# A change to a kernel

A Trainium2 kernel in raw Bass. Each change is traced through the code before it is run; then its result is given, and at the end why.

## The inputs

From the reference program:

~~~python
D_MODEL = 1024
BATCH = 1
SEQ = 512
DEPTH = 1
D_MIX = D_MODEL
GLA_HEADS = 4
GLA_DV = D_MIX // 2 // GLA_HEADS
GLA_DK = GLA_DV // 2
GLA_LOWRANK = 16
GLA_TAU = 16.0
GLA_CHUNK = 64
SWA_HEADS = 8
SWA_KV_HEADS = 2
SWA_HD = (D_MIX - GLA_HEADS * GLA_DV) // SWA_HEADS
SWA_WINDOW = 128
D_FF = 2816
CONV_K = 3
EPS = 1e-6
GLA_Q = GLA_HEADS * GLA_DK
GLA_K = GLA_HEADS * GLA_DK
GLA_V = GLA_HEADS * GLA_DV
GLA_R = GLA_HEADS * GLA_DV
SWA_Q = SWA_HEADS * SWA_HD
SWA_K = SWA_KV_HEADS * SWA_HD
SWA_V = SWA_KV_HEADS * SWA_HD
SPLITS = (GLA_Q, GLA_K, GLA_V, GLA_R, GLA_LOWRANK, SWA_Q, SWA_K, SWA_V)
P_IN = sum(SPLITS)
DEPTH_2 = 2
HEAD_DIM = 64
FOX_HEADS = 8
NSA_HEADS = 8
NSA_KV_GROUPS = 2
NSA_GROUP_SIZE = NSA_HEADS // NSA_KV_GROUPS
CMP_BLOCK = 32
CMP_STRIDE = 16
SLC_BLOCK = 64
N_SELECT = 16
WINDOW = 512
Q_BLOCK = 128
POOL_WINDOWS = (2, 4, 8, 16)
POOL_GROUP = D_MODEL // len(POOL_WINDOWS)
FFN_HIDDEN = -(-8 * D_MODEL // (3 * 256)) * 256
RMS_EPS = 1e-6
BIG = 1e30
def setup_inputs(seed=0):
    out = dict(first_inputs(seed))
    for name, value in second_inputs(seed + 1).items():
        if name != "x":
            out[name + "_2"] = value
    return out
def setup_inputs(seed=0):
    import zlib
    import numpy as np
    out = dict(_drawn_inputs(seed))
    spreads = {}
    factors = {'b_alpha': 2.935,
     'gla_norm': 5.276,
     'q_norm': 8.0,
     'k_norm': 8.0,
     'sinks': 33.816,
     'ffn_norm': 3.578,
     'conv_b': 3.412,
     'nsa_cmp_pe_2': 6.157,
     'pool_scale_2': 3.695}
    for name, (base, spread) in spreads.items():
        noise = np.random.default_rng([zlib.crc32(name.encode()), seed]).standard_normal(out[name].shape)
        drawn = base * np.exp(spread * noise) if base else spread * noise
        out[name] = __import__('jax').numpy.asarray(drawn.astype(out[name].dtype))
    for name, factor in factors.items():
        out[name] = (out[name] * factor).astype(out[name].dtype)
    return out
~~~

## The kernel

This version passes the check below. Parts that the changes do not touch are left out, as marked.

~~~python
import numpy as np
import concourse.bass as bass
from concourse import mybir
from contextlib import ExitStack
P = 128
S = 512
D = 1024
KD = D // P
FF = 2816
KF = FF // P
WU = 8
EPS = 1e-6
HD = 64
CHUNK = 64
NCH = S // CHUNK
NB = S // P
NCMP = 31
BIG = 1e33
NHEADS = 8
SLOPE = [2.0 ** -(h + 1) for h in range(NHEADS)]
NPOOL, MAXW = 4, 16
GW = D // NPOOL
RAW, SPL = 4, 2
PHASES = [("in_a", 19), ("out_a", 8), ("up_a", 44), ("down_a", 22), ("in_b", 23), ("out_b", 8),
          ("up_b0", 44), ("down_b0", 22), ("pool", 2), ("up_b1", 44), ("down_b1", 22)]
FIRST, COUNT, ORDER = {}, {}, [p[0] for p in PHASES]
_n = 0
for _name, _c in PHASES:
    FIRST[_name], COUNT[_name] = _n, _c
    _n += _c
DOWN_END = {(KF * (m + 1) - 1) // WU: m for m in range(KD)}
DOWN_INNER = [m for m in range(KD) if KF * (m + 1) % WU]
DOWN_BASE = {"down_a": 0, "down_b0": len(DOWN_INNER), "down_b1": 2 * len(DOWN_INNER)}
FLOW = [("norm", 0), ("gemm", "in_a"), ("mix_a", 0), ("gemm", "out_a"), ("norm", 1), ("gemm", "up_a"),
        ("gemm", "down_a"), ("norm", 2), ("gemm", "in_b"), ("mix_b", 0), ("gemm", "out_b"), ("post", 3),
        ("norm", 4), ("gemm", "up_b0"), ("gemm", "down_b0"), ("post", 5), ("norm", 6), ("gemm", "pool"),
        ("post", 7), ("norm", 8), ("gemm", "up_b1"), ("gemm", "down_b1"), ("post", 9)]
GAIN = {0: "mix_norm", 1: "ffn_norm", 2: "g00", 3: "g01", 4: "g02", 5: "g03", 6: "g10", 7: "g11",
        8: "g12", 9: "g13"}
STREAMED = {1: "out_a", 2: "down_a", 3: "out_b", 5: "down_b0", 7: "pool", 9: "down_b1"}
BOUNDARY = [0, 4, 6, 8]
APPLIED = [0, 1, 2, 4, 6, 8]
POSTS = [3, 5, 7, 9]
XMODE = ("out_a", "down_a")
VEC = {}
# ... lines 46 to 51 left out
NVEC = _c
def build(nc, xT, vecs, conv, sinks, w_alpha2, pe, cmp_w1, cmp_w2, weights, yT, flow=FLOW):
    f32, f32r, bf16 = mybir.dt.float32, mybir.dt.float32r, mybir.dt.bfloat16
    ALU, ACT, AX = mybir.AluOpType, mybir.ActivationFunctionType, mybir.AxisListType
# ... lines 56 to 59 left out
    with ctx:
        def sb(name, shape, dt=f32, where=ctx):
            return where.enter_context(nc.sbuf_tensor(name, shape, dt))
        def sem(name):
            return ctx.enter_context(nc.semaphore(name))
# ... lines 65 to 70 left out
        rstd = sb("rstd", [P, S])
# ... lines 72 to 149 left out
        ps = ctx.enter_context(nc.psum_tensor("ps", [P, 8, S], f32))
        raw_ready = [sem(f"raw_ready{i}") for i in range(RAW)]
        hi_done, lo_done, unit_done = sem("hi_done"), sem("lo_done"), sem("unit_done")
        down_done = sem("down_done")
        evac = {p: sem(f"evac_{p}") for p in names}
# ... lines 155 to 157 left out
        hid = {k: sem("hidden_" + k) for k in ("tap2", "tap1", "tap0", "silu", "prod", "ahi", "alo")}
# ... lines 159 to 166 left out
        A = {k: sem("a_" + k) for k in (
# ... lines 168 to 171 left out
        B = {}
        if has_b:
            B = {k: sem("b_" + k) for k in (
# ... lines 175 to 178 left out
        BANK_MS = 4
        LN_EXP = "natural_log_exp_and_others"
        RSTD_OF = {"in_a": 0, "up_a": 1, "in_b": 2, "up_b0": 4, "pool": 6, "up_b1": 8}
        POOL_BANK, MEAN_BANK = [0, 2, 5, 0], [4, 7, 2, 3, 5, 6, 0, 1]
        if flow[-1][0] == "post":
            final_sem, final_count = x_done, 8 * (POSTS.index(flow[-1][1]) + 1)
        else:
            final_sem, final_count = evac[names[-1]], 8
        mix_unit = FIRST["in_b"]
        def units(eng, first, last, peel, step):
            for u in range(first, min(peel, last)):
                step(u, 0)
            first = max(first, peel)
            loops = (last - first) // 4
            if loops >= 2:
                with eng.Fori(0, loops) as i:
                    for u in range(first, first + 4):
                        step(u, i)
                first += 4 * loops
            for u in range(first, last):
                step(u, 0)
        def tile(buf, t):
            return buf[:, bass.ds(t * S, S)]
        def col(name, t=0):
            return vec[:, VEC[name] + t:VEC[name] + t + 1]
        def peel_of(p):
            return COUNT[p] if p[:4] == "down" else 4
        ITEMS_A = [(t, half, b) for t in range(4) for half in range(2) for b in range(NB)]
        ITEMS_B = [(br, t, half, b) for t in range(4) for half in range(2) for b in range(NB)
                   for br in ("slc", "win")]
        ITEMS_B += [("fox", t, half, b) for t in range(4) for half in range(2) for b in range(NB)]
        ZSQ, ZSK, ZSV, ZLR, ZGK, ZGQ, ZGV, ZGR = 0, 4, 5, 6, 7, 9, 11, 15
        ALONE = {"in_a": 6, "in_b": 11}
        LEAD = {"in_a": 20, "in_b": 16}
        LOOPED = {"in_a": 92, "in_b": 96}
        SPREAD = {"in_a": 34, "in_b": 86}
        NORMS_SWA = [4, 7, 10, 13, 16, 20]
        AFTER_SWA = [92, 100, 102, 104]
        BESIDE_B = [3, 2, 1, 0]
        def blocks_by(p, s):
            if p == "in_b":
                weight = [BESIDE_B[item[3]] for item in ITEMS_B[0:SPREAD[p]]]
                done = sum(weight[0:s + 1]) if s >= 0 else 0
                return LEAD[p] + (LOOPED[p] - LEAD[p]) * done // sum(weight)
            return min(LOOPED[p], LEAD[p] - (-(LOOPED[p] - LEAD[p]) * (s + 1) // SPREAD[p]))
        def finished_at(p, s):
            a = ALONE[p]
            return range(a + blocks_by(p, s - 1) // 8, a + blocks_by(p, s) // 8)
        GLA_LOGIT, GLA_KDT, GLA_SCORE, GLA_GVT = [0, 2], [9, 11], [13, 15, 17, 19], [21, 23, 25, 27]
        GLA_BANK = [4, 5, 7, 3]
        ZQ, ZKC, ZVC, ZKS, ZVS, ZKW, ZVW, ZFV, ZFQ, ZFK = 1, 5, 6, 7, 8, 9, 10, 11, 15, 19
        ZV = [ZVS, ZVW, ZFV, ZFV + 1, ZFV + 2, ZFV + 3]
        ZNC = [ZKC, ZVC, ZVS, ZVW, ZFV, ZFV + 1, ZFV + 2, ZFV + 3]
        GROUPS_B = [("nsa", t, half) for t in range(4) for half in range(2)] + [("fox", t, 0) for t in range(4)]
        NSA_KC, NSA_VC, NSA_CS, FOX_V = 1, [3, 5], [7, 9], [11, 13, 15, 17]
        NSA_CT, CT_HEADS = [18, 19, 22, 23, 26, 27, 30, 31], [0, 4, 1, 5, 2, 6, 3, 7]
        FOX_NC = [33 + 2 * h for h in range(NHEADS)]
        STORED = [(4 + t, ZQ + t) for t in range(4)] + [(t, ZFQ + t) for t in range(2)]
        SPLIT_AT = [88, 89, 89, 90, 90, 91]
        N_ITEMS_B = len(ITEMS_B)
        block = ctx.enter_context(nc.Block())
        @block.sync
        def _(sp):
            for p in names:
                n0 = FIRST[p]
                def load(u, i, p=p, n0=n0):
                    n = n0 + u
                    if n >= RAW:
                        sp.wait_ge(lo_done, n - RAW + 1 + 4 * i)
                    sp.dma_start(raw[n % RAW][:, :],
                                 weights[p][bass.ds(u + 4 * i, 1), :, :].rearrange("a p c -> (a p) c")
                                 ).then_inc(raw_ready[n % RAW], 16)
                    if n == 0:
                        for m in range(1, KD, 2):
                            sp.dma_start(x[:, m * S:m * S + S], xT[:, m * S:m * S + S]).then_inc(ld_x[m], 16)
                units(sp, 0, COUNT[p], 4, load)
            for m in range(KD):
                sp.wait_ge(final_sem, final_count - KD + m + 1)
                sp.dma_start(yT[:, m * S:m * S + S], x[:, m * S:m * S + S]).then_inc(stored, 16)
            sp.wait_ge(stored, 16 * KD)
        @block.gpsimd
        def _(pool):
            pool.dma_start(convw[:, :], conv).then_inc(ld_vec, 16)
# ... lines 262 to 264 left out
            def fill(ins):
                n_filled[0] += 1
                ins.then_inc(filled, 1)
                pool.wait_ge(filled, n_filled[0])
            def select(out, pattern, base, chan, op, value):
                return pool.affine_select(out=out, in_=out, compare_op=op, fill=value, base=base,
                                          pattern=pattern, channel_multiplier=chan)
# ... lines 272 to 292 left out
            if has_b:
                pool.wait_ge(unit_done, mix_unit + 1)
                for half in range(2):
                    rows = slice(HD * half, HD * half + HD)
# ... lines 297 to 313 left out
            if "pool" in names:
                pool.wait_ge(unit_done, FIRST["down_b0"] + COUNT["down_b0"])
                for g in range(NPOOL):
                    w = 2 << g
                    fill(pool.memset(band[:, 2 * g:2 * g + 2, :], 1.0 / w))
                    fill(pool.tensor_copy(band[:, 2 * g + 1, 0:w - 1], invc[:, 0:w - 1]))
                    pair = band[:, 2 * g:2 * g + 2, :]
                    fill(select(pair, [[0, 2], [-1, P]], w - 1, 1, ALU.is_ge, 0.0))
                    fill(pool.memset(spill[:, g, :], 1.0 / w))
                    fill(select(spill[:, g, :], [[-1, MAXW]], w - 1 - P, 1, ALU.is_ge, 0.0))
                fill(select(band[:, :, :], [[0, 2 * NPOOL], [1, P]], 0, -1, ALU.is_ge, 0.0))
                pool.tensor_tensor(band[:, :, :], band[:, :, :],
                                   ident[:, :].rearrange("p (a t) -> p a t", a=1).broadcast_to([P, 2 * NPOOL, P]),
                                   ALU.subtract).then_inc(B["band"], 1)
        @block.scalar
        def _(act):
            def split_hi(n, i):
                act.wait_ge(raw_ready[n % RAW], 16 * (n // RAW + 1 + i))
                if n >= SPL:
                    act.wait_ge(unit_done, n - SPL + 1 + 4 * i)
                act.activation(whi[n % SPL][:, :], raw[n % RAW][:, :], ACT.Copy).then_inc(hi_done, 1)
            def evacuate(p, u, i):
                n = FIRST[p] + u
                if p[:2] == "in":
                    return
                if p[:2] == "up":
                    if u % 2:
                        hidden(p, u, i)
                elif p[:4] == "down":
                    if u in DOWN_END:
                        m = DOWN_END[u]
                        if m in DOWN_INNER:
                            act.wait_ge(down_done, DOWN_BASE[p] + DOWN_INNER.index(m) + 1)
                        else:
                            act.wait_ge(unit_done, n + 1)
                        normalized(p, m, m % 4, None)
                elif p[:3] == "out":
                    act.wait_ge(unit_done, n + 1)
                    normalized(p, u, u % 4, None)
            def normalized(p, m, bank, scale):
                if p in XMODE:
                    act.wait_ge(evac[p], m + 1)
                if m >= 2:
                    act.wait_ge(sq_used, sq_base[p] + m - 1)
                src = tile(x, m) if p in XMODE else ps[:, bank, :]
                scale = 1.0 if scale is None else scale
                act.activation(sq[:, m % 2, :], src, ACT.Square, scale=scale).then_inc(sq_ready, 1)
                if p not in XMODE:
                    act.activation(tile(mt, m), ps[:, bank, :], ACT.Copy, scale=scale).then_inc(evac[p], 1)
                if p == "down_a":
                    act.activation(tile(hhi, m), tile(x, m), ACT.Copy, scale=col(GAIN[2], m)).then_inc(h_hi, 1)
            def hidden(p, u, i):
                k, f, fi = hid, u // 2, 2 * i
                done = pair_base[p] + f + fi
                if f >= 1 or p != "up_a":
                    act.wait_ge(k["prod"], done)
                if p == "up_a":
                    for s in range(2):
                        c = f + s * KF
                        act.wait_ge(evac[p], u + s + 4 * i)
                        act.activation(cvt[:, s, :], pre[:, s, :], ACT.Identity,
                                       bias=convw[:, bass.ds(3 * 2 * KF + c + fi, 1)],
                                       scale=convw[:, bass.ds(2 * 2 * KF + c + fi, 1)]).then_inc(k["tap2"], 1)
                    act.wait_ge(k["tap0"], 2 * f + 1 + 2 * fi)
                    act.activation(sil[:, :], cvt[:, 0, :], ACT.Silu).then_inc(k["silu"], 1)
                else:
                    act.wait_ge(evac[p], u + 4 * i)
                    act.activation(sil[:, :], pre[:, 0, :], ACT.Silu).then_inc(k["silu"], 1)
                act.wait_ge(k["prod"], done + 1)
                act.activation(tile(ahi, f + fi), gated[:, :], ACT.Copy).then_inc(k["ahi"], 1)
            def gemm(p):
                n0, count = FIRST[p], ALONE.get(p, COUNT[p])
                if p[:2] == "up":
                    act.preload_act_table(ACT.Silu)
                if p[:4] == "down":
                    act.preload_act_table_set(LN_EXP)
                def step(u, i):
                    split_hi(n0 + u, i)
                    evacuate(p, u - 2, i)
                units(act, 2, count, peel_of(p), step)
                for k in range(2):
                    evacuate(p, count - 2 + k, 0)
                    n = n0 + count + k
                    if n < n_units:
                        split_hi(n, 0)
            def beside(p, u):
                n = FIRST[p] + u + 2
                if n < n_units:
                    split_hi(n, 0)
            def statistics(e):
                act.wait_ge(ms_ready, e + 1)
                act.activation(rstd[:, :], ps[:, BANK_MS, :], ACT.Ln, bias=epsc[:, 0:1]).then_inc(rstd_ln, 1)
                act.wait_ge(rstd_ln, e + 1)
                act.activation(rstd[:, :], rstd[:, :], ACT.Exp, scale=-0.5).then_inc(rstd_ready, 1)
            def norm(e):
                for m in range(KD if e != 2 else 0):
# ... lines 410 to 423 left out
            def mix_a():
# ... lines 425 to 427 left out
                for j in range(6):
                    if j < 5:
                        act.wait_ge(evac[p], ZSQ + j + 1)
                        if j >= 2:
                            act.wait_ge(A["nms"], j - 1)
# ... lines 433 to 516 left out
                for t in range(4):
                    act.wait_ge(A["oc"], t + 1)
                    act.activation(tile(hhi, 4 + t), tile(za, ZSQ + t), ACT.Copy).then_inc(A["ohi"], 1)
                act.wait_ge(evac[p], COUNT[p])
                for h in range(4):
                    act.activation(tile(za, ZGR + h), tile(za, ZGR + h), ACT.Silu).then_inc(A["sig"], 1)
# ... lines 523 to 525 left out
            def mix_b():
# ... lines 527 to 545 left out
                act.preload_act_table(ACT.Gelu_apprx_tanh)
                act.wait_ge(B["hid"], 2)
                for kv in range(2):
                    act.activation(glu[:, 32 * kv:32 * kv + NCMP], ps[:, 3, 32 * kv:32 * kv + NCMP],
# ... lines 550 to 552 left out
                for s in range(N_ITEMS_B + 6):
# ... lines 554 to 601 left out
                    for k, (row, t) in enumerate(STORED):
                        if SPLIT_AT[k] == s:
                            act.wait_ge(unit_done, FIRST[p] + COUNT[p])
                            act.wait_ge(B["oc"], k + 1)
                            act.activation(tile(hhi, row), tile(zb, t), ACT.Copy).then_inc(B["ohi"], 1)
                    for u in finished_at(p, s):
                        beside(p, u)
            def pool_layer():
# ... lines 610 to 613 left out
                for g in range(NPOOL):
                    if g % 2:
                        act.wait_ge(unit_done, FIRST[p] + g // 2 + 1)
                    else:
                        act.wait_ge(B["z"], g // 2 + 1)
# ... lines 619 to 639 left out
                    pool_layer()
                elif kind == "gemm":
                    gemm(what)
                elif kind == "post":
                    statistics(what)
                elif kind == "mix_a":
                    mix_a()
                elif kind == "mix_b":
                    mix_b()
        @block.vector
        def _(dve):
            def split_lo(n, i):
                dve.wait_ge(hi_done, n + 1 + 4 * i)
                dve.tensor_tensor(wlo[n % SPL][:, :], raw[n % RAW][:, :], whi[n % SPL][:, :].bitcast(f32),
                                  ALU.subtract).then_inc(lo_done, 1)
            def summed(p, m):
                dve.wait_ge(sq_ready, sq_base[p] + m + 1)
                if m >= 1:
                    dve.wait_ge(sq_used, sq_base[p] + m)
                dve.tensor_tensor(sumsq[:, :], sumsq[:, :], sq[:, m % 2, :], ALU.add).then_inc(sq_used, 1)
            def residual(p, m, bank):
                if p in XMODE:
                    dve.tensor_tensor(tile(x, m), ps[:, bank, :], tile(x, m), ALU.add).then_inc(evac[p], 1)
                summed(p, m)
                if p == "down_a":
                    lower(2, 8 * APPLIED.index(2), m)
            def evacuate(p, u, i):
                n = FIRST[p] + u
                if p[:2] == "in":
                    z = za if p == "in_a" else zb
                    if u == 0:
                        dve.wait_ge(rstd_ready, RSTD_OF[p] + 1)
                    dve.wait_ge(unit_done, n + 1 + 4 * i)
                    bank = u % 4 if u < ALONE.get(p, COUNT[p]) else 6
                    dve.tensor_tensor(tile(z, u + 4 * i), ps[:, bank, :], rstd[:, :], ALU.mult
                                      ).then_inc(evac[p], 1)
                elif p[:2] == "up":
                    hidden(p, u, i)
                elif p[:4] == "down":
                    if u in DOWN_END:
                        m = DOWN_END[u]
                        if m in DOWN_INNER:
                            dve.wait_ge(down_done, DOWN_BASE[p] + DOWN_INNER.index(m) + 1)
                        else:
                            dve.wait_ge(unit_done, n + 1)
                        residual(p, m, m % 4)
                elif p[:3] == "out":
                    dve.wait_ge(unit_done, n + 1)
                    residual(p, u, u % 4)
            def hidden(p, u, i):
                k, f, fi = hid, u // 2, 2 * i
                done = pair_base[p] + f + fi
                if u == 0:
                    dve.wait_ge(rstd_ready, RSTD_OF[p] + 1)
                if u % 2 == 0 and f >= 1 and p != "up_a":
                    dve.wait_ge(k["silu"], done)
                if p == "up_a" and f >= 1:
                    dve.wait_ge(k["tap2"], u - 1 + 4 * i)
                dve.wait_ge(unit_done, FIRST[p] + u + 1 + 4 * i)
                dve.tensor_tensor(pre[:, u % 2, :], ps[:, u % 4, :], rstd[:, :], ALU.mult).then_inc(evac[p], 1)
                if u % 2 == 0:
                    return
                if p == "up_a":
                    for s in range(2):
                        c = f + s * KF
                        dve.wait_ge(k["tap2"], 2 * f + s + 1 + 2 * fi)
                        dve.scalar_tensor_tensor(out=cvt[:, s, 1:S], in0=pre[:, s, 0:S - 1],
                                                 scalar=convw[:, bass.ds(2 * KF + c + fi, 1)],
                                                 in1=cvt[:, s, 1:S], op0=ALU.mult, op1=ALU.add
                                                 ).then_inc(k["tap1"], 1)
                        dve.wait_ge(k["tap1"], 2 * f + s + 1 + 2 * fi)
                        dve.scalar_tensor_tensor(out=cvt[:, s, 2:S], in0=pre[:, s, 0:S - 2],
                                                 scalar=convw[:, bass.ds(c + fi, 1)],
                                                 in1=cvt[:, s, 2:S], op0=ALU.mult, op1=ALU.add
                                                 ).then_inc(k["tap0"], 1)
                    dve.wait_ge(k["tap0"], 2 * f + 2 + 2 * fi)
                    other = cvt[:, 1, :]
                else:
                    dve.wait_ge(evac[p], u + 1 + 4 * i)
                    other = pre[:, 1, :]
                dve.wait_ge(k["silu"], done + 1)
                if f >= 1 or p != "up_a":
                    dve.wait_ge(k["alo"], done)
                dve.tensor_tensor(gated[:, :], other, sil[:, :], ALU.mult).then_inc(k["prod"], 1)
                dve.wait_ge(k["ahi"], done + 1)
                dve.tensor_tensor(tile(alo, f + fi), gated[:, :], tile(ahi, f + fi).bitcast(f32),
                                  ALU.subtract).then_inc(k["alo"], 1)
            def gemm(p):
                n0, count = FIRST[p], ALONE.get(p, COUNT[p])
                if p in sq_base:
                    clear_sum(p)
                def step(u, i):
                    split_lo(n0 + u, i)
                    evacuate(p, u - 2, i)
                units(dve, 2, count, peel_of(p), step)
                for k in range(2):
                    evacuate(p, count - 2 + k, 0)
                    n = n0 + count + k
                    if n < n_units:
                        split_lo(n, 0)
            def clear_sum(p):
                e = next(e for e, q in STREAMED.items() if q == p)
                dve.memset(sumsq[:, :], 0.0).then_inc(zeroed, 1)
                dve.wait_ge(zeroed, sorted(STREAMED).index(e) + 1)
            def beside(p, u):
                evacuate(p, u, 0)
                n = FIRST[p] + u + 2
                if n < n_units:
                    split_lo(n, 0)
            def norm(e):
                if e == 0:
                    dve.wait_ge(ld_gain, 16)
                if e - 1 not in POSTS and e != 2:
                    for m in range(KD):
                        lower(e, 8 * APPLIED.index(e), m)
                if e == 0:
                    split_lo(1, 0)
            def lower(e, base, m):
                dve.wait_ge(h_hi, base + m + 1)
                dve.scalar_tensor_tensor(out=tile(hlo, m), in0=tile(x, m), scalar=col(GAIN[e], m),
                                         in1=tile(hhi, m).bitcast(f32), op0=ALU.mult, op1=ALU.subtract
                                         ).then_inc(h_lo, 1)
            def post(e):
# ... lines 763 to 765 left out
                for m in range(KD + 1):
                    if m < KD:
                        dve.scalar_tensor_tensor(out=tile(mt, m), in0=tile(mt, m), scalar=col(GAIN[e], m),
                                                 in1=rstd[:, :], op0=ALU.mult, op1=ALU.mult).then_inc(post_done, 1)
                    if m >= 1 and split:
                        lower(e + 1, 8 * APPLIED.index(e + 1), m - 1)
# ... lines 772 to 774 left out
            def mix_a():
                p = "in_a"
                for j in range(5):
                    dve.wait_ge(A["nrstd"], j + 1)
                    dve.wait_ge(evac[p], ZSQ + j + 1)
                    dve.scalar_tensor_tensor(out=tile(za, ZSQ + j), in0=tile(za, ZSQ + j),
                                             scalar=col("q_norm" if j < 4 else "k_norm"), in1=rst2[:, j % 2, :],
                                             op0=ALU.mult, op1=ALU.mult).then_inc(A["nq"], 1)
                    if j in (1, 3):
                        beside(p, ALONE[p] + j // 2)
                dve.wait_ge(ld_vec, 48)
                dve.tensor_scalar(nsink[:, :], sink[:, :], -1.0, None, ALU.mult).then_inc(A["nsink"], 1)
                dve.wait_ge(A["bias"], NHEADS)
                dve.wait_ge(A["nsink"], 1)
                dve.wait_ge(A["nq"], 5)
                for s in range(len(ITEMS_A) + 6):
# ... lines 791 to 814 left out
                    if t >= 0 and s % 8 == 3:
# ... lines 816 to 819 left out
                        for half in range(2):
# ... lines 821 to 823 left out
                            dve.tensor_tensor(view[0], view[1],
                                              fcA[:, c:c + 4].rearrange("p (b d) -> p b d", d=1)
                                              .broadcast_to([P, NB, HD]), ALU.mult).then_inc(A["swon"], 1)
                    if s in GLA_LOGIT:
                        t = GLA_LOGIT.index(s)
# ... lines 829 to 847 left out
                    if s == 7:
                        dve.wait_ge(A["ed"], 1)
                        dve.wait_ge(evac[p], ZGK + 2)
                        dve.tensor_tensor(kd[:, :], gk, kd[:, :], ALU.mult).then_inc(A["kd"], 1)
                    if s == 8:
                        dve.wait_ge(A["enb"], 1)
                        dve.wait_ge(A["kd"], 1)
                        dve.tensor_tensor(gk, gk, la[:, :], ALU.mult).then_inc(A["ke"], 1)
                    if s == 11:
                        dve.wait_ge(A["eb"], 1)
                        dve.wait_ge(evac[p], ZGQ + 2)
                        dve.scalar_tensor_tensor(out=gq, in0=gq, scalar=HD ** -0.5, in1=eb[:, :], op0=ALU.mult,
                                                 op1=ALU.mult).then_inc(A["qe"], 1)
                    if s - 1 in GLA_SCORE:
                        h = GLA_SCORE.index(s - 1)
                        dve.wait_ge(A["score"], h + 1)
                        dve.tensor_tensor(tile(aT, h).rearrange("p (b c) -> p b c", c=P),
                                          ps[:, 7, :].rearrange("p (b c) -> p b c", c=P),
                                          cmask[:, :].rearrange("p (b c) -> p b c", b=1).broadcast_to([P, NB, P]),
                                          ALU.mult).then_inc(A["masked"], 1)
                    for u in finished_at(p, s):
                        beside(p, u)
                dve.memset(state[:, :, 0, :], 0.0).then_inc(A["st"], 1)
                for n in range(NCH - 1):
                    for t in range(2):
# ... lines 873 to 876 left out
                        dve.scalar_tensor_tensor(out=state[:, t, n + 1, :], in0=state[:, t, n, :],
                                                 scalar=eb[:, c:c + 1],
                                                 in1=ps[:, 2 * t + n % 2, (n // 2) * P:(n // 2) * P + P],
                                                 op0=ALU.mult, op1=ALU.add).then_inc(A["st"], 1)
                beside(p, 17)
                for h in range(4):
# ... lines 883 to 885 left out
                    dve.scalar_tensor_tensor(out=tile(aT, h), in0=ps[:, GLA_BANK[h], :], scalar=col("gla_norm"),
                                             in1=rst2[:, h % 2, :], op0=ALU.mult, op1=ALU.mult).then_inc(A["on"], 1)
                for t in range(4):
                    dve.wait_ge(A["ohi"], t + 1)
                    dve.tensor_tensor(tile(hlo, 4 + t), tile(za, ZSQ + t), tile(hhi, 4 + t).bitcast(f32),
                                      ALU.subtract).then_inc(A["olo"], 1)
                for h in range(5):
                    if h < 4:
                        dve.wait_ge(A["on"], h + 1)
                        dve.wait_ge(A["sig"], h + 1)
                        dve.tensor_tensor(tile(aT, h), tile(aT, h), tile(za, ZGR + h), ALU.mult).then_inc(A["og"], 1)
                    if h:
                        dve.wait_ge(A["ohi"], 4 + h)
                        dve.tensor_tensor(tile(hlo, h - 1), tile(aT, h - 1), tile(hhi, h - 1).bitcast(f32),
                                          ALU.subtract).then_inc(A["olo"], 1)
            def mix_b():
                p = "in_b"
                dve.wait_ge(evac[p], ALONE[p])
                dve.tensor_scalar(sq[0:8, 0, :], zb[0:8, 0:S], vec[0:8, VEC["b_f"]:VEC["b_f"] + 1], None, ALU.add
                                  ).then_inc(B["fz"], 1)
# ... lines 906 to 923 left out
                dve.tensor_tensor_scan(sq[0:8, 2, :], invc[0:8, 0:1].broadcast_to([8, S]), sq[0:8, 0, :], 0.0,
                                       ALU.mult, ALU.add).then_inc(B["fc"], 1)
                beside(p, 11)
                beside(p, 12)
# ... lines 928 to 931 left out
                def over_keys(v):
                    return v.rearrange("p (g n) -> p g n", n=1).broadcast_to([P, 32, 32])
                dve.wait_ge(const_b, 1)
                dve.wait_ge(B["bias"], NHEADS)
                dve.wait_ge(B["hid"], 2)
                for s in range(N_ITEMS_B + 6):
                    if s < N_ITEMS_B:
# ... lines 939 to 952 left out
                    if s - 1 in NSA_CS:
                        g = NSA_CS.index(s - 1)
                        dve.wait_ge(B["cs"], g + 1)
                        for k in range(4):
                            h = 4 * g + k
                            dve.scalar_tensor_tensor(out=pc4[:, h, :], in0=distC[:, :], scalar=-8 * SLOPE[h],
                                                     in1=ps[:, 7, k * P:k * P + P],
                                                     op0=ALU.mult, op1=ALU.add).then_inc(B["cb"], 1)
                    if s == 11:
                        dve.wait_ge(B["cb"], NHEADS)
# ... lines 963 to 966 left out
                    if s == 14:
                        dve.wait_ge(B["ce"], 1)
                        dve.tensor_tensor(pc4, pc4, maskC[:, :].rearrange("p (h c) -> p h c", h=1)
                                          .broadcast_to([P, NHEADS, P]), ALU.mult).then_inc(B["ck"], 1)
                    if s == 15:
                        dve.wait_ge(B["ck"], 1)
                        dve.tensor_reduce(csum, pg, AX.X, ALU.add).then_inc(B["csum"], 1)
                    if s == 16:
# ... lines 975 to 981 left out
                        cv = csum.rearrange("p (h b) -> p h b", b=NB)
                        dve.tensor_tensor(cv, cv, cg, ALU.mult).then_inc(B["cf"], 1)
                    if s == 17:
                        dve.wait_ge(B["cf"], 3)
                        dve.tensor_tensor(pg, pg, over_keys(csum), ALU.mult).then_inc(B["cp"], 1)
                    for j, (kind, t, half) in enumerate(GROUPS_B):
                        end = 8 * (j + 1)
# ... lines 989 to 1001 left out
                        if s == end + 3:
                            dve.wait_ge(B["pv"], end)
                            dve.wait_ge(B["fac"], 3 * min(j + 1, 8) + 2 * max(j - 7, 0))
                            if kind == "nsa":
# ... lines 1006 to 1008 left out
                                dve.tensor_tensor(pr, ps[:, 4 + half, :].rearrange("p (r b d) -> p r b d", r=2, b=NB),
                                                  f.rearrange("p (b r d) -> p r b d", r=2, d=1)
                                                  .broadcast_to([P, 2, NB, HD]), ALU.mult).then_inc(B["prod"], 1)
                                dve.wait_ge(B["prod"], j + 1)
                                if t and half == 0:
# ... lines 1014 to 1016 left out
                            else:
                                dve.wait_ge(B["ot"], 4 + t)
                                for half in range(2):
                                    view = [v.rearrange("p (b h d) -> p b h d", h=2, d=HD)[:, :, half, :]
                                            for v in (sq[:, 1, :], ps[:, 4 + t % 2, :])]
                                    dve.tensor_tensor(view[0], view[1],
                                                      f[:, 4 * half:4 * half + 4].rearrange("p (b d) -> p b d", d=1)
                                                      .broadcast_to([P, NB, HD]), ALU.mult).then_inc(B["on"], 1)
                        if s == end + 5 and kind == "fox" and t >= 2:
                            dve.wait_ge(B["ohi"], 4 + t + 1)
# ... lines 1027 to 1035 left out
            def pool_layer():
# ... lines 1037 to 1039 left out
                for g in range(NPOOL):
                    if g % 2:
                        dve.wait_ge(unit_done, FIRST[p] + g // 2 + 1)
                    else:
                        dve.wait_ge(B["z"], g // 2 + 1)
                    for b in range(2, NB):
                        dve.tensor_scalar(zt[:, b, g * GW:g * GW + GW],
                                          ps[:, POOL_BANK[g] + 1, (b - 2) * GW:(b - 2) * GW + GW],
                                          rcol[:, b:b + 1], None, ALU.mult).then_inc(B["zc_dve"], 1)
                    if g == 1:
                        split_lo(FIRST[p] + 2, 0)
# ... lines 1051 to 1070 left out
        def _(pe_):
            def three(out, slot, j, hi, lo, start, stop):
                wh, wl = whi[slot][:, j * P:j * P + P], wlo[slot][:, j * P:j * P + P]
                pe_.matmul(out, wh, hi, start=start, stop=False)
                pe_.matmul(out, wh, lo, start=False, stop=False)
                return pe_.matmul(out, wl, hi, start=False, stop=stop)
            def operand_ready(p, k):
                if p in RSTD_OF:
                    pe_.wait_ge(h_lo, 8 * list(RSTD_OF).index(p) + k + 1)
                else:
                    pe_.wait_ge(A["olo"] if p == "out_a" else B["olo"], k + 1)
            def block_mm(p, u, j, bank, first, last):
                return three(ps[:, bank, :], (FIRST[p] + u) % SPL, j, tile(hhi, j), tile(hlo, j), first, last)
            def beside(p, start, end):
                for g in range(start, end):
                    u, j = ALONE[p] + g // 8, g % 8
                    if j == 0:
                        pe_.wait_ge(lo_done, FIRST[p] + u + 1)
                        if u > ALONE[p]:
                            pe_.wait_ge(evac[p], u)
                    last = block_mm(p, u, j, 6, j == 0, j == 7)
                    if j == 7:
                        last.then_inc(unit_done, 1)
            def gemm(p):
                n0 = FIRST[p]
                up = {"down_a": "up_a", "down_b0": "up_b0", "down_b1": "up_b1"}.get(p)
                def step(u, i):
                    n = n0 + u
                    slot = n % SPL
                    pe_.wait_ge(lo_done, n + 1 + 4 * i)
                    if up:
                        if u == 0:
                            pe_.wait_ge(hid["alo"], pair_base[up] + KF - 1)
                        for j in range(WU):
                            m, r = (WU * u + j) // KF, (WU * u + j) % KF
                            if r == 0 and m >= 4:
                                pe_.wait_ge(evac[p], m - 3)
                            if m == 0 and r == KF - 1:
                                pe_.wait_ge(hid["alo"], pair_base[up] + KF)
                            last = three(ps[:, m % 4, :], slot, j, tile(ahi, r), tile(alo, r), r == 0, r == KF - 1)
                            if r == KF - 1 and j < WU - 1:
                                last.then_inc(down_done, 1)
                        last.then_inc(unit_done, 1)
                        return
                    if u >= 4:
                        pe_.wait_ge(evac[p], u - 3 + 4 * i)
                    e = RSTD_OF.get(p)
                    order = [4, 5, 6, 7, 0, 1, 2, 3] if p[:3] == "out" else range(KD)
                    for k, j in enumerate(order):
                        if u == 0:
                            operand_ready(p, k)
                        last = block_mm(p, u, j, u % 4, k == 0, k == KD - 1)
                        if u == 0 and e in BOUNDARY:
                            if k == KD - 1:
                                last.then_inc(unit_done, 1)
                            squares(e, k)
                    if u == 0 and e in BOUNDARY:
                        return
                    last.then_inc(unit_done, 1)
                    if u == 0 and e is not None:
                        statistics(e)
                units(pe_, 0, ALONE.get(p, COUNT[p]), peel_of(p), step)
            def statistics(e):
                if e in STREAMED:
                    pe_.wait_ge(sq_used, sq_base[STREAMED[e]] + KD)
                    pe_.matmul(ps[:, BANK_MS, :], ones[:, :], sumsq[:, :], start=True, stop=True).then_inc(ms_ready, 1)
                    return
                for m in range(KD):
                    squares(e, m)
            def squares(e, m):
                if e == 0 and m == 0:
                    pe_.wait_ge(const_0, 1)
                pe_.wait_ge(bsq_ready, 8 * BOUNDARY.index(e) + m + 1)
                last = pe_.matmul(ps[:, BANK_MS, :], ones[:, :], sq[:, m % 2, :], start=m == 0, stop=m == KD - 1)
                last.then_inc(ms_ready if m == KD - 1 else bsq_used, 1)
            def mix_a():
                p = "in_a"
                pe_.wait_ge(ld_vec, 48)
                beside(p, 0, NORMS_SWA[0])
                pe_.wait_ge(evac[p], ZSV + 1)
                for b in range(NB):
                    last = pe_.transpose(ps[:, 7, b * P:b * P + P], za[:, ZSV * S + b * P:ZSV * S + b * P + P],
# ... lines 1153 to 1165 left out
                for s in range(len(ITEMS_A) + 6):
# ... lines 1167 to 1204 left out
                    if s in GLA_LOGIT:
                        t = GLA_LOGIT.index(s)
                        pe_.wait_ge(evac[p], ZLR + 1)
                        if t:
                            pe_.wait_ge(A["logit_b"], 1)
# ... lines 1210 to 1236 left out
                    if s in GLA_GVT:
                        h = GLA_GVT.index(s)
                        pe_.wait_ge(evac[p], ZGV + h + 1)
                        if h == 0:
                            pe_.wait_ge(A["masked"], 4)
# ... lines 1242 to 1284 left out
            def mix_b():
                p = "in_b"
                def transposed(t, bank):
                    for b in range(NB):
                        c = t * S + b * P
                        last = pe_.transpose(ps[:, bank, b * P:b * P + P], zb[:, c:c + P], ident[:, :])
                    last.then_inc(B["vt"], 1)
                pe_.wait_ge(evac[p], ALONE[p])
                for j in range(2):
                    transposed(ZV[j], j)
# ... lines 1295 to 1299 left out
                for kv in range(2):
                    for l in range(32):
                        buf = tile(zb, ZKC + kv) if l < 16 else pTB[:, kv, :]
                        by = buf.rearrange("p (n l) -> p l n", l=16)
                        for g in range(2):
                            rows = slice(HD * g, HD * g + HD)
                            last = pe_.matmul(ps[rows, 3, 32 * kv:32 * kv + NCMP], cw1[rows, kv, l * HD:l * HD + HD],
                                              by[rows, l % 16, l // 16:l // 16 + NCMP], start=l == 0, stop=l == 31)
                    last.then_inc(B["hid"], 1)
                beside(p, 8, 16)
                pe_.wait_ge(B["vt_c"], 2)
                pe_.wait_ge(B["gx"], 1)
                pe_.wait_ge(B["gelu"], 2)
                for s in range(N_ITEMS_B + 6):
                    if s < N_ITEMS_B:
# ... lines 1315 to 1320 left out
                        if kind == "fox":
                            pe_.wait_ge(evac[p], ZFK + t + 1)
                        last = pe_.matmul(ps[:, s % 2, 0:w], zb[rows, q * S + b * P:q * S + b * P + P],
                                          zb[rows, k * S:k * S + w], start=True, stop=kind != "fox")
# ... lines 1325 to 1405 left out
                    if s in FOX_V:
                        j = FOX_V.index(s)
                        pe_.wait_ge(evac[p], ZFV + j + 1)
                        if j == 0:
                            pe_.wait_ge(B["cb"], 8)
# ... lines 1411 to 1491 left out
def _tiles(w, n):
    return np.ascontiguousarray(w.reshape(KD, P, n, P).transpose(2, 1, 0, 3).reshape(n, P, KD * P))
def _pairs(w, axis):
    shape = w.shape
    w = np.moveaxis(w, axis, 0)
    w = w.reshape(2, 4, HD, -1).transpose(1, 0, 2, 3).reshape(w.shape)
    return np.moveaxis(w, 0, axis).reshape(shape)
def _down(w):
    w = w.reshape(KF, P, KD, P).transpose(2, 0, 1, 3).reshape(KF, WU, P, P)
    return np.ascontiguousarray(w.transpose(0, 2, 1, 3).reshape(KF, P, WU * P))
def _up(a, b):
    return np.ascontiguousarray(np.stack([_tiles(a, KF), _tiles(b, KF)], 1).reshape(2 * KF, P, KD * P))
def _cols(v):
    return v.reshape(-1, P).T
# ... lines 1506 to 1525 left out
    weights = {
        "in_a": _tiles(in_a, 19), "out_a": _tiles(out_a, 8),
        "up_a": _up(i["w_up"][0][:, 0:FF], i["w_up"][0][:, FF:]), "down_a": _down(i["w_down"][0]),
        "in_b": _tiles(in_b, 23), "out_b": _tiles(out_b, 8),
        "up_b0": _up(i["ffn_w_gate_2"][0], i["ffn_w_up_2"][0]), "down_b0": _down(i["ffn_w_down_2"][0]),
        "pool": np.ascontiguousarray(pw.reshape(2, P, 8 * P)),
# ... lines 1532 to 1553 left out
def program(nc, arrays, flow=FLOW):
    f32 = mybir.dt.float32
    args = {k: nc.dram_tensor(k, a.shape, f32, kind="ExternalInput").ap() for k, a in arrays.items()}
    y = nc.dram_tensor("yT", (P, KD * S), f32, kind="ExternalOutput").ap()
    weights = {p: args.pop("w_" + p) for p in ORDER}
    build(nc, weights=weights, yT=y, flow=flow, **args)
def kernel(**inputs):
    import concourse.bacc as _bacc
    from concourse.bass_utils import run_bass_kernel_spmd as _run
    arrays = arrays_of({k: np.asarray(a) for k, a in inputs.items()})
    nc = _bacc.Bacc("TRN2", target_bir_lowering=False, num_devices=1)
    program(nc, arrays)
    r = _run(nc, [arrays], core_ids=[0])
    y = np.asarray(r.results[0]["yT"])
    return np.ascontiguousarray(y.reshape(P, KD, S).transpose(2, 1, 0).reshape(1, S, D))
~~~

## The check

Each version is built for the chip and then run in the instruction-level simulator with its race detector on. The run must end, and the outputs must be finite and agree with the reference within bounds. A version can fail by a data race, a semaphore race, a deadlock, NaN or inf, wrong values, a read of memory that it has not written, or a refusal by the build. The simulator fills memory that was never written with NaN and refuses most reads of bytes that still belong to an earlier tile. The race detector takes semaphore waits and drains, with what follows from them, as order. Queue order serves between TensorE's matmuls and transposes, except in the row-tile case below; on another engine it does not order a compute instruction's write after an earlier compute instruction's read, whatever the distance. It also counts as data races, when nothing orders them, two engines on one PSUM bank and 32-partition quadrant, reads included; two matmuls from different row tiles of one tiling mode into one bank and quadrant; and two Pool instructions in which different Q7 cores both read or both write the same 16 partitions, the cores being counted from each operand's start partition. A wait on an engine's compute instruction covers its earlier compute instructions. Most reads of SBUF or PSUM bytes last written under another tensor's name are refused, padding included.

## Change 1, to the kernel above

~~~diff
--- before.py
+++ after.py
@@ -20,7 +20,7 @@
 SLOPE = [2.0 ** -(h + 1) for h in range(NHEADS)]
 NPOOL, MAXW = 4, 16
 GW = D // NPOOL
-RAW, SPL = 4, 2
+RAW, SPL, LOOP = 4, 3, 12
 PHASES = [("in_a", 19), ("out_a", 8), ("up_a", 44), ("down_a", 22), ("in_b", 23), ("out_b", 8),
           ("up_b0", 44), ("down_b0", 22), ("pool", 2), ("up_b1", 44), ("down_b1", 22)]
 FIRST, COUNT, ORDER = {}, {}, [p[0] for p in PHASES]
@@ -189,12 +189,12 @@
             for u in range(first, min(peel, last)):
                 step(u, 0)
             first = max(first, peel)
-            loops = (last - first) // 4
+            loops = (last - first) // LOOP
             if loops >= 2:
                 with eng.Fori(0, loops) as i:
-                    for u in range(first, first + 4):
+                    for u in range(first, first + LOOP):
                         step(u, i)
-                first += 4 * loops
+                first += LOOP * loops
             for u in range(first, last):
                 step(u, 0)
         def tile(buf, t):
@@ -244,9 +244,9 @@
                 def load(u, i, p=p, n0=n0):
                     n = n0 + u
                     if n >= RAW:
-                        sp.wait_ge(lo_done, n - RAW + 1 + 4 * i)
+                        sp.wait_ge(lo_done, n - RAW + 1 + LOOP * i)
                     sp.dma_start(raw[n % RAW][:, :],
-                                 weights[p][bass.ds(u + 4 * i, 1), :, :].rearrange("a p c -> (a p) c")
+                                 weights[p][bass.ds(u + LOOP * i, 1), :, :].rearrange("a p c -> (a p) c")
                                  ).then_inc(raw_ready[n % RAW], 16)
                     if n == 0:
                         for m in range(1, KD, 2):
@@ -328,9 +328,9 @@
         @block.scalar
         def _(act):
             def split_hi(n, i):
-                act.wait_ge(raw_ready[n % RAW], 16 * (n // RAW + 1 + i))
+                act.wait_ge(raw_ready[n % RAW], 16 * (n // RAW + 1 + LOOP // RAW * i))
                 if n >= SPL:
-                    act.wait_ge(unit_done, n - SPL + 1 + 4 * i)
+                    act.wait_ge(unit_done, n - SPL + 1 + LOOP * i)
                 act.activation(whi[n % SPL][:, :], raw[n % RAW][:, :], ACT.Copy).then_inc(hi_done, 1)
             def evacuate(p, u, i):
                 n = FIRST[p] + u
@@ -363,21 +363,21 @@
                 if p == "down_a":
                     act.activation(tile(hhi, m), tile(x, m), ACT.Copy, scale=col(GAIN[2], m)).then_inc(h_hi, 1)
             def hidden(p, u, i):
-                k, f, fi = hid, u // 2, 2 * i
+                k, f, fi = hid, u // 2, LOOP // 2 * i
                 done = pair_base[p] + f + fi
                 if f >= 1 or p != "up_a":
                     act.wait_ge(k["prod"], done)
                 if p == "up_a":
                     for s in range(2):
                         c = f + s * KF
-                        act.wait_ge(evac[p], u + s + 4 * i)
+                        act.wait_ge(evac[p], u + s + LOOP * i)
                         act.activation(cvt[:, s, :], pre[:, s, :], ACT.Identity,
                                        bias=convw[:, bass.ds(3 * 2 * KF + c + fi, 1)],
                                        scale=convw[:, bass.ds(2 * 2 * KF + c + fi, 1)]).then_inc(k["tap2"], 1)
                     act.wait_ge(k["tap0"], 2 * f + 1 + 2 * fi)
                     act.activation(sil[:, :], cvt[:, 0, :], ACT.Silu).then_inc(k["silu"], 1)
                 else:
-                    act.wait_ge(evac[p], u + 4 * i)
+                    act.wait_ge(evac[p], u + LOOP * i)
                     act.activation(sil[:, :], pre[:, 0, :], ACT.Silu).then_inc(k["silu"], 1)
                 act.wait_ge(k["prod"], done + 1)
                 act.activation(tile(ahi, f + fi), gated[:, :], ACT.Copy).then_inc(k["ahi"], 1)
@@ -649,7 +649,7 @@
         @block.vector
         def _(dve):
             def split_lo(n, i):
-                dve.wait_ge(hi_done, n + 1 + 4 * i)
+                dve.wait_ge(hi_done, n + 1 + LOOP * i)
                 dve.tensor_tensor(wlo[n % SPL][:, :], raw[n % RAW][:, :], whi[n % SPL][:, :].bitcast(f32),
                                   ALU.subtract).then_inc(lo_done, 1)
             def summed(p, m):
@@ -669,9 +669,9 @@
                     z = za if p == "in_a" else zb
                     if u == 0:
                         dve.wait_ge(rstd_ready, RSTD_OF[p] + 1)
-                    dve.wait_ge(unit_done, n + 1 + 4 * i)
+                    dve.wait_ge(unit_done, n + 1 + LOOP * i)
                     bank = u % 4 if u < ALONE.get(p, COUNT[p]) else 6
-                    dve.tensor_tensor(tile(z, u + 4 * i), ps[:, bank, :], rstd[:, :], ALU.mult
+                    dve.tensor_tensor(tile(z, u + LOOP * i), ps[:, bank, :], rstd[:, :], ALU.mult
                                       ).then_inc(evac[p], 1)
                 elif p[:2] == "up":
                     hidden(p, u, i)
@@ -687,15 +687,15 @@
                     dve.wait_ge(unit_done, n + 1)
                     residual(p, u, u % 4)
             def hidden(p, u, i):
-                k, f, fi = hid, u // 2, 2 * i
+                k, f, fi = hid, u // 2, LOOP // 2 * i
                 done = pair_base[p] + f + fi
                 if u == 0:
                     dve.wait_ge(rstd_ready, RSTD_OF[p] + 1)
                 if u % 2 == 0 and f >= 1 and p != "up_a":
                     dve.wait_ge(k["silu"], done)
                 if p == "up_a" and f >= 1:
-                    dve.wait_ge(k["tap2"], u - 1 + 4 * i)
-                dve.wait_ge(unit_done, FIRST[p] + u + 1 + 4 * i)
+                    dve.wait_ge(k["tap2"], u - 1 + LOOP * i)
+                dve.wait_ge(unit_done, FIRST[p] + u + 1 + LOOP * i)
                 dve.tensor_tensor(pre[:, u % 2, :], ps[:, u % 4, :], rstd[:, :], ALU.mult).then_inc(evac[p], 1)
                 if u % 2 == 0:
                     return
@@ -715,7 +715,7 @@
                     dve.wait_ge(k["tap0"], 2 * f + 2 + 2 * fi)
                     other = cvt[:, 1, :]
                 else:
-                    dve.wait_ge(evac[p], u + 1 + 4 * i)
+                    dve.wait_ge(evac[p], u + 1 + LOOP * i)
                     other = pre[:, 1, :]
                 dve.wait_ge(k["silu"], done + 1)
                 if f >= 1 or p != "up_a":
@@ -1091,13 +1091,21 @@
                     last = block_mm(p, u, j, 6, j == 0, j == 7)
                     if j == 7:
                         last.then_inc(unit_done, 1)
+            def two_units(p, e):
+                for k in range(KD):
+                    operand_ready(p, k)
+                    for u in range(2):
+                        last = block_mm(p, u, k, u, k == 0, k == KD - 1)
+                        if k == KD - 1:
+                            last.then_inc(unit_done, 1)
+                    squares(e, k)
             def gemm(p):
                 n0 = FIRST[p]
                 up = {"down_a": "up_a", "down_b0": "up_b0", "down_b1": "up_b1"}.get(p)
                 def step(u, i):
                     n = n0 + u
                     slot = n % SPL
-                    pe_.wait_ge(lo_done, n + 1 + 4 * i)
+                    pe_.wait_ge(lo_done, n + 1 + LOOP * i)
                     if up:
                         if u == 0:
                             pe_.wait_ge(hid["alo"], pair_base[up] + KF - 1)
@@ -1113,8 +1121,13 @@
                         last.then_inc(unit_done, 1)
                         return
                     if u >= 4:
-                        pe_.wait_ge(evac[p], u - 3 + 4 * i)
+                        pe_.wait_ge(evac[p], u - 3 + LOOP * i)
                     e = RSTD_OF.get(p)
+                    if p in ("up_b0", "up_b1") and u < 2:
+                        if u == 0:
+                            pe_.wait_ge(lo_done, n + 2)
+                            two_units(p, e)
+                        return
                     order = [4, 5, 6, 7, 0, 1, 2, 3] if p[:3] == "out" else range(KD)
                     for k, j in enumerate(order):
                         if u == 0:
~~~

### Trace

1. The hunks, in order.
- Constants: `SPL` goes from 2 to 3 and `LOOP = 12` is new. This touches the slots `whi[n % SPL]` and `wlo[n % SPL]`.
- `units`: a trip covers 12 units instead of 4.
- SP `load`: the wait on `lo_done` and the weight row use `LOOP * i`.
- ACT `split_hi`: `raw_ready` advances by `LOOP // RAW * i`, and `unit_done` by `LOOP * i`.
- ACT `hidden`: `fi = LOOP // 2 * i`, with `evac` offsets to match.
- DVE `split_lo`, `evacuate` and `hidden`: the same substitution on `hi_done`, `unit_done`, `tap2`, `evac` and the z tile index.
- PE: new `two_units`, on PSUM banks 0 and 1 plus `squares` on bank 4. It is called for `up_b0` and `up_b1`, after an added wait `lo_done >= n + 2`.
- PE `step`: `LOOP * i` in the `lo_done` and `evac` waits.

2. Which phases still loop? With peel 4, `up_*` has (44-4)//12 = 3 trips, covering units 4..39, and 40..43 are unrolled at i = 0 with their true u. On SP, `in_a` has 15//12 = 1 and `in_b` has 19//12 = 1, both below 2, so neither loops. `out_*` gives 4//12 = 0, `in_b` with ALONE 11 gives 7//12 = 0, and down is fully peeled on ACT, DVE and PE, while on SP it has 18//12 = 1, again below 2. Only the up phases loop, on all four engines alike.

3. Are static indices periodic in 12? The raw slot uses n % 4, the split slot n % 3, the PSUM bank u % 4 and `pre` u % 2. All four divide 12, so the slot named in trip 0 is right in trips 1 and 2. With SPL = 3 the old period of 4 would have failed; 12 is a common multiple.

4. Semaphore values for `up_a`, FIRST = 27. Trip 1, u = 4 is true unit 16, n = 43. ACT waits on `raw_ready[31 % 4 = 3]` for 16*(7+1+3) = 176. Unit 43 is the eleventh in slot 3 (3, 7, ..., 43), hence 176. `unit_done` is 31-3+1+12 = 41, so unit 40 is complete; it used slot 40 % 3 = 1, the same as 43 % 3. Last trip, u = 15, i = 2 is unit 39, n = 66: the static n is 42, slot 2, and `raw_ready` is 16*(10+1+6) = 272. Unit 66 is the seventeenth in that slot, and 17*16 = 272. These agree.

5. `hidden` in trip 1, u = 5: f = 2, fi = 6, true pair 8, true unit 17. `evac` waits 5+s+12 = 17+s, while the halves are evacuations 17 and 18. `tap0` waits 2*2+1+12 = 17, the first `tap0` of pair 8. DVE waits for `tap2` of 2*2+s+1+12 = 17+s. The `convw` columns c+fi advance by six. On the next even unit, u = 6, `tap2` is 6-1+12 = 17: `pre[:, 0]` has been read for pair 8. No old `4 * i` is left in the printed bodies.

6. Are the three split slots protected against overwriting? ACT writes `whi[n % 3]` after `unit_done >= n-2`, so unit n-3, its previous user, is done on PE. That unit's matmuls waited on `lo_done`, so DVE's read of the same `whi` is finished too. `wlo[n % 3]` is written after `hi_done >= n+1`, which carries the same ACT wait. For n = 2 the wait vanishes, and slot 2 has no earlier user. Raw slot reuse still waits for `lo_done >= n-3`. Closed.

7. `two_units` for `up_b0`, FIRST = 19+8+44+22+23+8 = 124. Units 124 and 125 sit in slots 1 and 2, so both are live together. At k = 0 both start, in separate banks 0 and 1; `first_mm` clears only its own bank's bits. Bank 4 carries the squares. The three interleaved groups never share a bank.

8. Does the added wait `lo_done >= 126` deadlock? DVE's `gemm("out_b")` tail runs `split_lo(124)` and `split_lo(125)` after evacuations that need only out_b units. ACT `split_hi(125)` needs `unit_done >= 123`, met by out_b alone. Neither needs a PE result of `up_b0`. For `up_b1`, FIRST = 192, unit 192 is split at `if g == 1`. The split of 193 is in a left-out line. DVE's gemm starts at u = 2 and DVE `norm(8)` is fully printed without it, so it sits in `pool_layer` or `post`, before PE's operands can all arrive. Its slot wait is now `unit_done >= 191`, a pool unit. Nothing printed forms a cycle.

9. Counts in `two_units`: at k = 7 unit 0 increments `unit_done`, then unit 1 does, giving 125 and 126. `squares(e, 7)` follows. Step u = 1 waits on `lo_done` and returns, adding no increment. `e` is 4 or 8, both in BOUNDARY, so skipping `statistics(e)` matches the old return. The order `operand_ready(k)`, matmuls, `squares(k)` stays, so `bsq_used` still feeds ACT. `up_a` and `pool` keep the old route.

10. Bank 1 is now written at k = 0, earlier than before. Can an old reader remain? The first `h_lo` wait comes after DVE's post work and, through `h_hi`, after ACT's `statistics` of that layer. Both follow the out_b evacuations of banks 0..3. For `up_b1`, pool banks 0 and 1 are read before `post(7)` on both engines. Unit 4 waits for `evac >= 1` and unit 5 for 2. DVE reading bank 0 after `unit_done` 125 meets PE only in bank 1 or later. Closed.

11. Did anything lean on the stronger old ACT wait? In `mix_a`, ACT writes `tile(hhi, 4 + t)` after `A["oc"]` only, before `evac[p] >= COUNT[p]`. PE unit 18 of in_a still reads hhi. The old `split_hi(20)` needed `unit_done >= 19`, which covers unit 18; the new one needs 18, covering unit 17 only. Whether another wait on PE work after block 104 precedes the write is in the left-out part of `mix_a`. DVE's hlo writes wait on `ohi`, and any earlier DVE evacuation of unit 18 covers them. `mix_b` has an explicit `unit_done >= FIRST + COUNT`. ACT's GLA norm results, which precede `on`, depend on PE work whose place against AFTER_SWA is unseen, so the question stays open.

12. None needs the split wait.

13. Space: one more `whi` and one more `wlo`, each 1024 fp32, add 8 KiB per partition. The declarations are largely left out and the total cannot be formed, so a refusal for space remains possible. Operands are of the same kinds as before, and a matmul still writes one 2 KiB bank.

14. Weighing. The counts, slots, banks and new PE order all close on printed lines. The riskiest printed new access is the early write of bank 1 in `two_units`, closed by `operand_ready(p, k)` through `h_lo`. Open and only possible are a race on hhi at the end of `mix_a` and the extra 8 KiB. The forecast is a pass, with the hhi race the first alternative.

Verdict before the run: it passes the check (chance of passing: 76 in 100).

### Result

The version passed the check.

## Why change 1 passed

A near version failed with a data race:

~~~text
RaceCondition: Single-core race (core 0)
READ(raw3) without proper synchronization with prior op WRITE(raw3) that updates raw_ready3 to 176, but this READ only waited on raw_ready3 >= 160. The prior op is SDMA packets on HWDGE queue of SP (qSPDynamicHW) engines 0,1,2,3,4,5,6,7,8,9,10,11,12,13,14,15 (#47 on engine 0).
Prior Instruction I-130 :  SP DMACopy out=[dt.float32@raw3_set:[[1024, 128], [1, 1024]], R64[SP_bcreg0_lo:SP_bcreg0_hi]] in=[dt.float32@w_up_a_set:R[SP_tmp_128][[1024, 128], [1, 1024]], R64[SP_bcreg0_lo:SP_bcreg0_hi]] queue=qSPDynamicHW mode=Copy oob_is_err=True cce_op=AluOpType.bypass single_packet=False ant_dge_precooked=True  update:S[raw_ready3]+=16
[cut]
~~~

From that version to this one:

~~~diff
--- before.py
+++ after.py
@@ -329,5 +329,5 @@
         def _(act):
             def split_hi(n, i):
-                act.wait_ge(raw_ready[n % RAW], 16 * (n // RAW + 1 + i))
+                act.wait_ge(raw_ready[n % RAW], 16 * (n // RAW + 1 + LOOP // RAW * i))
                 if n >= SPL:
                     act.wait_ge(unit_done, n - SPL + 1 + LOOP * i)
~~~

The riskiest count is the per-slot one. One loop trip now covers 12 units, and each of the four `raw` buffers is refilled `LOOP // RAW` = 3 times in it. `split_hi` must therefore move its wait by 3 refills per trip: `16 * (n // RAW + 1 + LOOP // RAW * i)`.

In `up_a` (FIRST 27), trip 1, u = 4 is unit 43. Its static n is 31, slot 3, so the wait is 16*(7+1+3) = 176. Units 3, 7, ..., 43 are eleven loads, which is also 176.

The near version adds only `i`, so it waits for 16*(7+1+1) = 144. The same engine had already waited for 160 at unit 39 (static n 39, trip 0), so 160 is the highest value it had seen. That matches the message: the write of `raw3` from `w_up_a` raises `raw_ready3` to 176, the read waited only on 160. The message's cut leaves the reader unnamed; likely it is ACT's `activation` copy in `split_hi`.

The rule that a read ordered by its load's semaphore needs the full increment of that load comes from the message, and the Trainium skill's page on DMA says the same: only the full count means that the data has landed. The static indices hold because 12 is a multiple of 4, 3 and 2.

On a chip. No chip run of this version is shown, and a pass in the simulator leaves that open.

The trace in hindsight. The forecast was right. Step 4 decided it: its 176 for unit 43 and 272 for unit 66 recount correctly, and 176 is the value in the near version's message. Step 3 closes the static slots and banks.

Step 14 ranks the early write of bank 1 as the riskiest access, while the near version broke at the count that step 4 had closed.

Step 8, for the split of unit 193, step 10, for the pool readers, and step 11 rested partly on left-out lines, and step 13 on left-out declarations. The pass settles for the checker that there is no deadlock at `lo_done`, no detected race on `hhi` at the end of `mix_a`, and room for the extra 8 KiB.

To carry over. When a rolled loop's trip grows from one refill of a buffer ring to several, recount each per-slot semaphore separately: its wait must advance per trip by the trip length divided by the ring size, times the increment of one refill (here 16), and every static slot index must have a period that divides the trip length.
